# A change to a kernel

A Trainium2 kernel in raw Bass. Each change is traced through the code before it is run; then its result is given, and at the end why.

## The inputs

From the reference program:

~~~python
D_MODEL = 1024
BATCH = 1
SEQ = 512
DEPTH = 1
GRID_W = 64
CTX_LEN = 256
MIX_WIDTH = D_MODEL // 2
HEAD_DIM = 64
GQA_HEADS = MIX_WIDTH // HEAD_DIM
GQA_KV_HEADS = GQA_HEADS // 4
NA_HEADS = MIX_WIDTH // HEAD_DIM
NA_WIN_ROWS = 8
NA_WIN_COLS = 16
FOURIER_WIDTH = MIX_WIDTH
FOURIER_GROUPS = 4
FOURIER_GROUP_DIM = FOURIER_WIDTH // FOURIER_GROUPS
CONV_WIDTH = MIX_WIDTH
CONV_KERNEL = 31
N_BRANCHES = 4
N_EXPERTS = 16
N_EXPERT_GROUPS = 4
EXPERTS_PER_GROUP = N_EXPERTS // N_EXPERT_GROUPS
TOP_K = 2
EXPERT_FF = D_MODEL // 2
Q_BLOCK = 128
ROPE_THETA = 10000.0
EPS = 1e-6
ATTN_SCALE = HEAD_DIM ** -0.5
GQA_Q_WIDTH = GQA_HEADS * HEAD_DIM
GQA_KV_WIDTH = GQA_KV_HEADS * HEAD_DIM
NA_WIDTH = NA_HEADS * HEAD_DIM
PROJ_SIZES = (GQA_Q_WIDTH, GQA_KV_WIDTH, GQA_KV_WIDTH, NA_WIDTH, NA_WIDTH, NA_WIDTH,
              FOURIER_WIDTH, 2 * CONV_WIDTH, N_BRANCHES * D_MODEL)
PROJ_SPLITS = tuple(int(v) for v in np.cumsum(PROJ_SIZES)[:-1])
DEPTH_2 = 2
RET_HEADS = 4
def setup_inputs(seed=0):
    out = dict(first_inputs(seed))
    for name, value in second_inputs(seed + 1).items():
        if name != "x":
            out[name + "_2"] = value
    return out
def setup_inputs(seed=0):
    import zlib
    import numpy as np
    out = dict(_drawn_inputs(seed))
    spreads = {}
    factors = {'norm1_g': 3.274,
     'q_norm_g': 8.0,
     'k_norm_g': 8.0,
     'na_rpb': 8.0,
     'conv_b': 3.572,
     'conv_norm_g': 5.69,
     'attn_norm_w_2': 2.677,
     'ret_norm_w_2': 6.888,
     'dsa_kv_norm_w_2': 8.0,
     'final_norm_w_2': 2.669}
    for name, (base, spread) in spreads.items():
        noise = np.random.default_rng([zlib.crc32(name.encode()), seed]).standard_normal(out[name].shape)
        drawn = base * np.exp(spread * noise) if base else spread * noise
        out[name] = jnp.asarray(drawn.astype(out[name].dtype))
    for name, factor in factors.items():
        out[name] = (out[name] * factor).astype(out[name].dtype)
    return out
~~~

## The kernel

This version passes the check below. Parts that the changes do not touch are left out, as marked.

~~~python
from contextlib import ExitStack
import concourse.bass as bass
from concourse import mybir
import numpy as np
F32 = mybir.dt.float32
F32R = mybir.dt.float32r
I32 = mybir.dt.int32
ALU = mybir.AluOpType
ACT = mybir.ActivationFunctionType
AX = mybir.AxisListType
P = 128
D = 1024
S = 512
C = 256
HD = 64
NK = D // P
NT = S // P
NC = C // P
UN = 512
UK = UN // P
SCALE = HD ** -0.5
EPS = 1e-6
# ... lines 23 to 28 left out
NHEADS = 16
KEYS = S + C
NSEL = 128
TAKEN = -3.0e38
BIG_E = 1.0e30
WIN = 127
# ... lines 35 to 42 left out
class Tally:
# ... lines 44 to 46 left out
    def at(self, name, k=1):
        v = self.n.get(name, 0) + k
        for i, adds in self.frames:
            if adds.get(name, 0):
                v = i * adds[name] + v
        return v
    def next(self, name, k=1):
        v = self.at(name, k)
        self.skip(name, k)
        return v
    def skip(self, name, k=1):
        self.n[name] = self.n.get(name, 0) + k
    def loop(self, count, body):
        key = (self.key, self.loops)
        self.loops += 1
        before = dict(self.n)
# ... lines 63 to 70 left out
class Sems(dict):
    def __init__(self, nc, ctx):
        super().__init__()
        self.nc, self.ctx = nc, ctx
    def __missing__(self, name):
        self[name] = self.ctx.enter_context(self.nc.semaphore(name))
# ... lines 77 to 84 stand in the diff
        n += 16 * k if b == s else 0
        if name == upto:
            break
    return n
def program(nc, t, out, turns, only_first=False):
    ctx = ExitStack()
    with ctx:
        def sb(name, shape, dt=F32):
            return ctx.enter_context(nc.sbuf_tensor(name, shape, dt))
        def flat(ap):
            return ap.rearrange("p a b -> p (a b)")
        sems = Sems(nc, ctx)
        X = sb("X", [P, NT, D])
        BIG = sb("BIG", [P, NT * D])
# ... lines 99 to 101 left out
        WH = [sb(f"WH{i}", [P, UK, UN], F32R) for i in range(2)]
        WL = [sb(f"WL{i}", [P, UK, UN], F32R) for i in range(2)]
        ST = [sb(f"ST{i}", [P, UK, S]) for i in range(2)]
        G = sb("G", [P, NK, S])
        Z = sb("Z", [P, 4, S + 2 * PADT])
        F = sb("F", [P, 2, 512])
        AT = sb("AT", [P, 3 * KEYS])
        QS = [sb(f"QS{i}", [P, S]) for i in range(2)]
        KS = [sb(f"KS{i}", [P, KEYS]) for i in range(2)]
        VS = [sb(f"VS{i}", [P, KEYS // P, HD]) for i in range(2)]
        ES = [sb(f"ES{i}", [P, 14, 64]) for i in range(2)]
# ... lines 113 to 121 left out
        RNW = sb("RNW", [P, 256])
# ... lines 123 to 125 left out
        SM = sb("SM", [P, 4, 32])
# ... lines 127 to 132 left out
        BK = [BKP[:, i * 512:(i + 1) * 512] for i in range(4)]
        SC = ctx.enter_context(nc.psum_tensor("SCP", [P, 1024], F32))
        TP = ctx.enter_context(nc.psum_tensor("TPP", [P, 1024], F32))
        OB = [BK[0][:, 0:HD], BK[1][:, 0:HD]]
        OT = [BK[0][s * HD:(s + 1) * HD, :] for s in range(2)]
        SCS = [SC[:, :], BKP[:, 1024:2048]]
        qT_d = nc.dram_tensor("qT_scratch", (NHEADS, HD, S), F32).ap()
        kT_d = nc.dram_tensor("kT_scratch", (NHEADS, HD, KEYS), F32).ap()
        v_d = nc.dram_tensor("v_scratch", (NHEADS, KEYS, HD), F32).ap()
        yT_d = nc.dram_tensor("yT_scratch", (512, S), F32).ap()
        gate_d = nc.dram_tensor("gate_scratch", (4 * NK, P, S), F32).ap()
        rpb_d = nc.dram_tensor("rpb_scratch", (8 * 15, 64, WIN), F32).ap()
        xg_d = nc.dram_tensor("xg_scratch", (NTILE * SLOTS, D), F32).ap()
        y_d = nc.dram_tensor("y_scratch", (NTILE * SLOTS, D), F32).ap()
        XN = BIG[:].rearrange("p (t d) -> p t d", t=NT)
        BV = BIG[:].rearrange("p (k s) -> p k s", k=NK)
        cH = flat(aH[:]).rearrange("p (k s) -> p k s", k=NK)
        cL = flat(aL[:]).rearrange("p (k s) -> p k s", k=NK)
        CTX = [flat(ST[i][:])[:, 0:D] for i in range(2)]
        CTN = flat(G[:])[:, 0:2 * D].rearrange("p (t d) -> p t d", t=2)
# ... lines 153 to 166 stand in the diff
        VR = F[0:V_ALL, 0, 0:P]
        CWR = F[0:NTAP, 1, :]
        WR = Z[:, 0, 0:NK * NEXP].rearrange("p (k e) -> p k e", k=NK)
        RPB = Z[0:120, 1, 0:WIN]
        RC = flat(ES[1][:])[:, 0:256].rearrange("p (t d) -> p t d", t=NT)
        RS = flat(ES[1][:])[:, 256:512].rearrange("p (t d) -> p t d", t=NT)
        GQ, GK = flat(ES[1][:])[:, 512:576], flat(ES[1][:])[:, 576:640]
        KNW = flat(ES[1][:])[:, 512:640]
# ... lines 175 to 183 left out
        XB = flat(ES[0][:])[:, 0:S]
        UKW, UVW = flat(ES[0][:])[:, 0:256], flat(ES[0][:])[:, 256:512]
        CU, CT = G[:, 0:4, :], G[:, 4:8, :]
        ZF = flat(Z[:])
# ... lines 188 to 191 left out
        CKT, KIT = ZF[:, 0:512], ZF[:, 512:1024]
        SG = ZF[:, 1024:2048].rearrange("p (t c) -> p t c", t=NT)
        SEL, QI = G[:, 0:4, :], G[:, 4:8, :]
        IX = [SEL[:, tt, 0:(tt + 1) * P] for tt in range(NT)]
        RP = TM
# ... lines 197 to 224 left out
        BANKS = [f"bank_free{j}" for j in range(4)]
        @block.sync
        def _(sp):
            T = Tally(sp, turns, "sp", {})
            slot = [0]
            def unit(src, n=UN, paused=False):
                s = slot[0]
                slot[0] ^= 1
                sp.wait_ge(sems["w_lo"], T.next("w_lo"))
                if paused:
                    sp.sem_inc(sems["paused"], 1)
                sp.dma_start(W[s][:, :, 0:n], src.rearrange("(k p) n -> p k n", p=P)).then_inc(sems[f"w_landed{s}"], 16)
            def blk(w, col, n=UN, paused=False):
                for r in range(2):
                    unit(w[r * UN:(r + 1) * UN, bass.ds(col, n)], n, paused)
            def load(dst, src, name):
                sp.dma_start(dst, src).then_inc(sems[name], 16)
            def row(ap, n):
                return ap.rearrange("(o n) -> o n", o=1).to_broadcast([P, n])
            def pick(ap, l):
                return ap[bass.ds(l, 1)].rearrange("a k n -> (a k) n")
# ... lines 246 to 288 left out
            sp.wait_ge(sems["st_filled1"], 4)
# ... lines 290 to 296 left out
                sp.sem_inc(sems["paused"], 1)
                gate_unit(u, col)
            def heads(count, base, nk, bias=None, before=None, gates=None):
                def qk(h, s):
                    for r in range(2):
                        load(QS[s][r * HD:(r + 1) * HD, :], pick(qT_d, h), f"qk_landed{s}")
                        load(KS[s][r * HD:(r + 1) * HD, 0:nk], pick(kT_d, h)[:, 0:nk], f"qk_landed{s}")
# ... lines 304 to 314 left out
                def later(i):
# ... lines 316 to 319 left out
                        sp.sem_inc(sems["paused"], 1)
# ... lines 321 to 323 left out
                    for s in range(2):
                        if bias is None:
                            T.skip("head_nm", NT)
                        else:
                            sp.wait_ge(sems["head_nm"], T.next("head_nm", NT))
                            sp.sem_inc(sems["paused"], 1)
                            bias(i * 2 + (2 + s), s)
                        sp.wait_ge(sems["head_oe"], T.next("head_oe"))
                        sp.sem_inc(sems["paused"], 1)
                        values(i * 2 + (base + 2 + s), s)
                T.loop(count // 2 - 1, later)
                if gates is not None and base == 0:
                    for u in range(2):
                        next_gates(u, gates + 2048 + 256 * u)
                T.skip("head_lo", 2)
# ... lines 339 to 359 stand in the diff
                        sp.wait_ge(sems[f"st_written{b}"], T.next(f"st_written{b}", stored(STORES_2, b)))
                        sp.sem_inc(sems["paused"], 1)
                sp.wait_ge(sems["ret_oe"], T.next("ret_oe", NT))
                sp.sem_inc(sems["paused"], 1)
                if s == 0:
                    load(XB, t["k_dilbias"], "xb_landed")
            for s in range(2):
                sp.wait_ge(sems[f"st_written{s}"], T.at(f"st_written{s}", stored(STORES_1, s, "nv" if s else "kv")))
# ... lines 368 to 370 left out
            sp.wait_ge(sems["rpb_stored"], T.at("rpb_stored", 16 * 8))
            def na_bias(h, s):
                if isinstance(h, int) and h == 0:
                    sp.wait_ge(sems["xg_zeroed"], T.next("xg_zeroed", 16 * NTILE))
                for rr in range(2):
                    src = bass.AP(rpb_d.tensor, h * (15 * 64 * WIN) + ((1 - rr) * 64 * WIN + 63),
# ... lines 377 to 391 left out
            sp.wait_ge(sems["st_written0"], T.next("st_written0", stored(STORES_1, 0)))
# ... lines 393 to 406 left out
            def experts_weights():
# ... lines 408 to 417 left out
                for m, (n, p) in enumerate(UNITS):
# ... lines 419 to 425 left out
                    if p < 4:
                        src = pick(t["w_expert_gu"][0], e)[p * 256:(p + 1) * 256, :]
                    else:
                        src = pick(t["w_expert_down"][0], e)[(p - 4) * 256:(p - 3) * 256, :]
# ... lines 430 to 443 left out
            def layer(l):
                w2 = pick(t["w_in_2"], l)
                blk(w2, 1408)
                sp.wait_ge(sems["es_free"], T.next("es_free"))
                sp.sem_inc(sems["paused"], 1)
                load(TC, t["k_retc"], "lay_landed")
                load(TS, t["k_rets"], "lay_landed")
                load(UKW, pick(t["dsa_w_uk_2"], l), "lay_landed")
                load(UVW, pick(t["dsa_w_uv_2"], l), "lay_landed")
# ... lines 453 to 464 stand in the diff
                blk(wo, UN)
                def chunk(c):
                    blk(pick(t["w_up_2"], l), c * UN)
                    for hf in range(2):
                        unit(t["w_down_2"][bass.ds(l, 1), bass.ds(c * UN, UN), hf * UN:(hf + 1) * UN]
                             .rearrange("a k n -> (a k) n"))
                sp.sem_inc(sems["paused"], 1)
# ... lines 472 to 475 left out
            for i in range(NT):
                sp.wait_ge(sems["out_ready"], T.next("out_ready"))
                sp.dma_start(out[0, i * P:(i + 1) * P, :], XN[:, i, :]).then_inc(sems["out_written"], 16)
            sp.wait_ge(sems["out_written"], T.next("out_written", 16 * NT))
        @block.gpsimd
        def _(pool):
# ... lines 482 to 488 left out
            def store(seq, name, dmas):
                s = [b for n, b, _ in seq if n == name][0]
                assert len(dmas) == [k for n, _, k in seq if n == name][0], name
                pool.wait_ge(sems[f"st_filled{s}"], T.next(f"st_filled{s}"))
                pool.sem_inc(sems["paused"], 1)
                for dst, src in dmas:
                    pool.dma_start(dst, src).then_inc(sems[f"st_written{s}"], 16)
            def qk(dst, s, b0=0, nb=4):
                return [(dst[2 * b:2 * b + 2].rearrange("h d s -> (h d) s"), STB[s][:, b0 + b, 0:dst.shape[2]])
                        for b in range(nb)]
            def vv(dst, s, nt):
                nh = dst.shape[0]
                return [(dst[:, i * P:(i + 1) * P, :].rearrange("h p d -> p h d"),
                         ST[s][:, i, 0:nh * HD].rearrange("p (h d) -> p h d", h=nh)) for i in range(nt)]
# ... lines 503 to 526 left out
            for i in range(NT):
                pool.wait_ge(sems["h2_ready"], i + 1)
                for k in range(2):
                    pool.indirect_dma_start(xg_d, bass.IndirectOffsetOnAxis(ap=SLOT[:, 2 * i + k:2 * i + k + 1], axis=0),
                                            XN[:, i, :], None).then_inc(sems["xg_written"], 16)
            pool.wait_ge(sems["y_stored0"], 16 * ((NTILE + 1) // 2))
            pool.wait_ge(sems["y_stored1"], 16 * (NTILE // 2))
            for i in range(NT):
                for k, dst in enumerate((XN, Y2)):
                    pool.indirect_dma_start(dst[:, i, :], None, y_d,
# ... lines 537 to 547 stand in the diff
                T.loop(2, layer)
            for s in range(2 if only_first else 3):
                pool.wait_ge(sems[f"st_written{s}"],
                             stored(STORES_1, s) + (0 if only_first else 2 * stored(STORES_2, s)))
# ... lines 552 to 554 left out
        def _(pe):
# ... lines 556 to 585 left out
            def blk(act, form, n=UN, nj=4, ready=None):
                unit(act, 0, form, n, True, False, nj, ready)
                unit(act, 4, form, n, False, True, nj, ready)
            def turn(name, src, nt, nk):
                for k in range(nk):
                    if k >= 2:
                        pe.wait_ge(sems[name + "_free"], T.next(name + "_free"))
                    for i in range(nt):
                        c0 = (k % 2) * 512 + i * P
                        mm = pe.transpose(TP[:, c0:c0 + P], src(i, k), IDN[:])
                    mm.then_inc(sems[name + "_tr"], 1)
                pe.wait_ge(sems[name + "_free"], T.next(name + "_free", min(2, nk)))
# ... lines 598 to 631 left out
            pe.wait_ge(sems["tm_ready"], T.next("tm_ready"))
# ... lines 633 to 636 left out
            pe.wait_ge(sems["tm_ready"], T.next("tm_ready"))
# ... lines 638 to 640 left out
            pe.wait_ge(sems["tm_ready"], T.next("tm_ready"))
# ... lines 642 to 662 left out
            def gates(n):
                u, j, half = n // 4, n % 4 // 2, n % 2
# ... lines 665 to 675 left out
            def attend(count, loads, keys, PTB, read, beside=None):
                chunks = lambda n: range(0, keys(n % NT), 512)
                def scores(n):
# ... lines 679 to 681 left out
                    nk = keys(tt)
                    for c0 in range(0, nk, 512):
                        c1 = min(nk, c0 + 512)
# ... lines 685 to 691 stand in the diff
                    pe.wait_ge(sems["head_pn"], T.next("head_pn"))
                    for c, c0 in enumerate(chunks(n)):
                        pe.wait_ge(sems["head_ptc"], T.next("head_ptc:free"))
                        bank = (n if len(chunks(n)) == 1 else c) % 2 * 512
                        for k0 in range(c0, min(c0 + 512, keys(n % NT)), P):
                            mm = pe.transpose(TP[:, bank + k0 - c0:bank + k0 - c0 + P], PR[n % 2][:, k0:k0 + P], IDN[:])
                        mm.then_inc(sems["head_pt"], 1)
                def values(s):
# ... lines 700 to 702 left out
                    pe.wait_ge(sems[f"head_landed{s}"], T.next(f"head_landed{s}", 16 * loads))
# ... lines 704 to 728 left out
                pe.sem_inc(sems["paused"], 1)
# ... lines 730 to 844 left out
            def layer(l):
                pe.wait_ge(sems["norm_xn"], T.next("norm_xn", NT))
                turn("norm", cols_of(XN), NT, NK)
                at = iter([(n, 1 + n // 8, n % 8) for n in range(24)])
                def index():
                    n, tt, ih = next(at)
                    nk = (tt + 1) * P
                    if n >= 2:
                        pe.wait_ge(sems["ix_act"], T.next("ix_act"))
                    p0 = (ih % 2) * HD
                    pe.matmul(SC[:, (n % 2) * 512:(n % 2) * 512 + nk],
                              QI[p0:p0 + HD, ih // 2, tt * P:(tt + 1) * P], KIT[p0:p0 + HD, 0:nk],
                              start=True, stop=True).then_inc(sems["ix_pe"], 1)
                def indexed(u):
                    def go(j):
                        index()
# ... lines 861 to 915 stand in the diff
                turn("norm", cols_of(XN), NT, 2)
                pe.wait_ge(sems["norm_lo"], T.next("norm_lo", 2))
# ... lines 918 to 926 left out
                pe.sem_inc(sems["paused"], 1)
# ... lines 928 to 931 left out
        def _(act):
# ... lines 933 to 941 left out
            def unit(evac=None, more=True):
                if more:
                    hi()
                T.skip("gemm_done:out", 4)
                if evac is not None:
                    T.skip("gemm_done:out", -4)
                    evac()
                    T.skip("gemm_done:out", 4)
            def blk(evac=None, more=True):
                unit()
                unit(evac, more)
                for b in BANKS:
                    T.skip(b)
# ... lines 955 to 976 left out
            def sink(name, nk, dst, w=S):
                for k in range(nk):
                    act.wait_ge(sems[name + "_tr"], T.next(name + "_tr"))
                    act.activation(dst(k), TP[:, (k % 2) * 512:(k % 2) * 512 + w], ACT.Copy).then_inc(
                        sems[name + "_free"], 1)
                act.wait_ge(sems[name + "_free"], T.next(name + "_free", nk))
# ... lines 983 to 1030 left out
            act.sem_inc(sems["st_filled1"], 1)
# ... lines 1032 to 1046 left out
            act.sem_inc(sems["st_filled0"], 1)
# ... lines 1048 to 1101 left out
                act.sem_inc(sems["paused"], 1)
# ... lines 1103 to 1113 left out
            def skip_banks():
                for b in BANKS:
                    T.skip(b)
# ... lines 1117 to 1208 left out
            def layer(l):
# ... lines 1210 to 1213 left out
                at = iter([(n, 1 + n // 8) for n in range(24)])
                def relu():
# ... lines 1216 to 1220 left out
                    act.activation(F[:, n % 2, 0:nk], SC[:, (n % 2) * 512:(n % 2) * 512 + nk], ACT.Relu).then_inc(
                        sems["ix_act"], 1)
                def indexed(u):
                    def go(j):
                        relu()
                        if j == 3 and IXTURNS[u] == 5:
                            relu()
                    return go
                def index_kw():
                    for j in range(4):
                        out(j)
                        act.activation(TM[:, j, 0:64], BK[j][:, 0:64], ACT.Copy)
                        act.activation(TM[:, j, 64:128], BK[j][:, 0:64], ACT.Copy)
                        act.activation(WIX[:, j, :], BK[j][:, 64:72], ACT.Copy,
                                       scale=8 ** -0.5 * 64 ** -0.5).then_inc(sems[BANKS[j]], 1)
                    act.wait_ge(sems[BANKS[3]], T.at(BANKS[3]))
                    act.sem_inc(sems["ki_out"], 1)
# ... lines 1238 to 1244 stand in the diff
                    act.sem_inc(sems["st_filled1"], 1)
                def gemm(evac, mid=None, more=True):
                    unit()
                    if mid:
                        mid()
                    unit(evac, more)
                    for b in BANKS:
                        T.skip(b)
                def relus(u):
                    def go():
# ... lines 1255 to 1282 stand in the diff
                gemm(copies(lambda j: ST[1][:, j, :], UN, 4, "st_filled1"), None, False)
                act.wait_ge(sems["sel_done"], T.next("sel_done"))
# ... lines 1285 to 1293 left out
                def chunk(c, more=True):
                    def relu():
                        for j in range(5):
                            if j < 4:
                                out(j)
                                act.activation(G[:, j, :], BK[j], ACT.Relu).then_inc(sems["e_sig"], 1)
# ... lines 1300 to 1307 left out
                act.sem_inc(sems["paused"], 1)
                T.loop(FF // UN - 1, chunk)
                chunk(FF // UN - 1, False)
            def begin2(name):
                s = [b for n, b, _ in STORES_2 if n == name][0]
                act.wait_ge(sems[f"st_written{s}"], T.next(f"st_written{s}", held[s]))
                held[s] = 16 * [k for n, _, k in STORES_2 if n == name][0]
# ... lines 1315 to 1322 left out
        def _(v):
# ... lines 1324 to 1328 left out
            def link(ins):
                ins.then_inc(sems[link_sem], 1)
                v.wait_ge(sems[link_sem], T.next(link_sem))
# ... lines 1332 to 1337 left out
            def unit(evac=None, more=True):
                if more:
                    lo()
                if evac is not None:
                    evac()
                T.skip("gemm_done:out", 4)
            def blk(evac=None, more=True):
                unit()
                unit(evac, more)
                skip_banks()
            def skip_banks():
                for b in BANKS:
                    T.skip(b)
            def out(j):
                v.wait_ge(sems["gemm_done"], T.at("gemm_done:out", j + 1))
            def rsqrt(y, m, work):
                link(v.tensor_scalar(y.bitcast(I32), m.bitcast(I32), -0.5, float(0x5F3759DF), ALU.mult, ALU.add))
                for _ in range(3):
                    link(v.scalar_tensor_tensor(work, m, -0.5, y, ALU.mult, ALU.mult))
                    link(v.tensor_tensor(work, work, y, ALU.mult))
                    link(v.scalar_tensor_tensor(y, work, 1.5, y, ALU.add, ALU.mult))
# ... lines 1359 to 1440 left out
            v.wait_ge(sems["tm_in"], T.next("tm_in"))
            rms(heads4(TM[:, 0:NC, 0:P]), NC, 2, GK)
            v.sem_inc(sems["tm_ready"], 1)
# ... lines 1444 to 1446 left out
            v.wait_ge(sems["tm_in"], T.next("tm_in"))
# ... lines 1448 to 1452 left out
            v.sem_inc(sems["tm_ready"], 1)
            blk()
            v.wait_ge(sems["tm_in"], T.next("tm_in"))
            rms(heads4(TM[:, :, 0:P]), NT, 2, GK)
            rope(heads4(TM[:, :, 0:P]), NT, 2)
            v.sem_inc(sems["tm_ready"], 1)
            for _ in range(4):
                blk()
            def conv_in():
                for j in range(4):
                    out(j)
                    v.tensor_tensor(Z[:, j, PADT:PADT + S], BK[j], CT[:, j, :], ALU.mult).then_inc(sems[BANKS[j]], 1)
                v.wait_ge(sems[BANKS[3]], T.at(BANKS[3]))
            v.wait_ge(sems["rpb_stored"], T.at("rpb_stored", 16 * 8))
            link(v.memset(Z[:], 0.0))
            blk(conv_in, False)
            def attend(count, keys, bias, put_out, load_incs, other=None, beside=None):
                def remainders(s):
# ... lines 1471 to 1477 stand in the diff
                    if n % NT == 0 and load_incs:
                        v.wait_ge(sems[f"bias_landed{n // NT}"], T.next(f"bias_landed{n // NT}", load_incs))
# ... lines 1480 to 1483 left out
                    else:
                        v.sem_inc(sems["paused"], 1)
# ... lines 1486 to 1525 left out
                v.sem_inc(sems["paused"], 1)
# ... lines 1527 to 1532 left out
                def go(i, s):
                    v.tensor_copy(ST[b][s * HD:(s + 1) * HD, bass.ds(i, 1), :].rearrange("p a q -> p (a q)"),
                                  OT[s]).then_inc(sems["head_oe"], 1)
# ... lines 1536 to 1567 left out
                    v.sem_inc(sems["paused"], 1)
# ... lines 1569 to 1572 left out
            v.wait_ge(sems["st_written0"], T.at("st_written0", stored(STORES_1, 0, "fourier")))
# ... lines 1574 to 1822 left out
            def layer(l):
# ... lines 1824 to 1827 left out
                v.wait_ge(sems["lay_landed"], T.next("lay_landed", 16 * 6))
                at = iter([(n, 1 + n // 8, n % 8) for n in range(24)])
                def index(count):
                    for _ in range(count):
                        n, tt, ih = next(at)
                        nk = (tt + 1) * P
                        v.wait_ge(sems["ix_act"], T.next("ix_act"))
                        w = WIX[:, tt, ih:ih + 1]
                        if ih == 0:
                            ins = v.tensor_scalar(IX[tt], F[:, n % 2, 0:nk], w, None, ALU.mult)
                        else:
# ... lines 1839 to 1844 stand in the diff
                    for r in range(n):
                        v.sem_inc(sems["paused"], 1)
                        link(v.max(TOP[:], IX[tt]))
                        v.sem_inc(sems["paused"], 1)
                        link(v.match_replace(IX[tt], TOP[:], IX[tt], TAKEN))
                def selected(tt):
                    link(v.tensor_scalar(IX[tt], IX[tt], 0.5 * TAKEN, NEG, ALU.is_gt, ALU.mult))
                def rotated():
# ... lines 1853 to 1864 left out
                    v.sem_inc(sems["tm_ready"], 1)
                    index(2)
                def ret_gate():
                    for j in range(4):
                        index(1)
# ... lines 1870 to 1875 stand in the diff
                blk()
# ... lines 1877 to 1931 stand in the diff
                        link(add_max(sb[:, 0:nk], sc[:, 0:nk], src(tt, nk), most))
                    return go
                def to_split(k0):
                    def go(i, s):
                        part = lambda ap: ap[s * HD:(s + 1) * HD, bass.ds(i + k0, 1), :].rearrange("p a q -> p (a q)")
                        link(v.tensor_copy(part(hH), OT[s]))
                        v.tensor_tensor(part(hL), OT[s], part(hH).bitcast(F32), ALU.subtract).then_inc(sems["head_oe"], 1)
# ... lines 1939 to 1945 stand in the diff
                split("norm", 2, hH[:], hL[:], None)
                blk(add_x(0, False))
                blk(add_x(1, False, "x5"))
                link(v.tensor_copy(AF[:, 3, :], VT[:, bass.ds(l * 8 + V_MLP, 8)]))
                normed("norm", lambda i: X[:, i, :], XN, NT)
# ... lines 1951 to 1959 left out
                v.sem_inc(sems["paused"], 1)
# ... lines 1961 to 2025 left out
~~~

## The check

Each version is built for the chip and then run in the instruction-level simulator with its race detector on. The run must end, and the outputs must be finite and agree with the reference within bounds. A version can fail by a data race, a semaphore race, a deadlock, NaN or inf, wrong values, a read of memory that it has not written, or a refusal by the build. The simulator fills memory that was never written with NaN and refuses most reads of bytes that still belong to an earlier tile. The race detector takes semaphore waits and drains, with what follows from them, as order. Queue order serves between TensorE's matmuls and transposes, except in the row-tile case below; on another engine it does not order a compute instruction's write after an earlier compute instruction's read, whatever the distance. It also counts as data races, when nothing orders them, two engines on one PSUM bank and 32-partition quadrant, reads included; two matmuls from different row tiles of one tiling mode into one bank and quadrant; and two Pool instructions in which different Q7 cores both read or both write the same 16 partitions, the cores being counted from each operand's start partition. A wait on an engine's compute instruction covers its earlier compute instructions. Most reads of SBUF or PSUM bytes last written under another tensor's name are refused, padding included.

## Change 1, to the kernel above

~~~diff
--- before.py
+++ after.py
@@ -77,8 +77,10 @@
         return self[name]
 STORES_1 = [("ctx_kv", 0, 2 + 2 * NC), ("ctx_nk", 1, 4), ("ctx_nv", 0, NC), ("nk", 0, 4), ("q", 1, 4),
             ("nq", 1, 4), ("kv", 0, 2 + 2 * NT), ("nv", 1, NT), ("fourier", 0, 1)]
-STORES_2 = [("rv", 1, NT), ("rqk", 0, 4), ("dk", 2, 4), ("sqk", 0, 4), ("sv", 1, NT), ("dq", 0, 4), ("dv", 1, NT)]
+STORES_2 = [("sqk", 0, 4), ("sv", 1, NT), ("rv", 1, NT), ("rqk", 0, 4), ("dk", 2, 4), ("dq", 0, 4), ("dv", 1, NT)]
 IXTURNS = [4, 5, 5, 5, 5]
+TOP_2 = [2, 2, 1, 2, 1, 2, 2, 1, 2, 1]
+TOP_3 = [1] * 12 + [2] * 2
 def stored(seq, s, upto=None):
     n = 0
     for name, b, k in seq:
@@ -153,14 +155,16 @@
         TM = AT[:, 0:NT * 512].rearrange("p (t c) -> p t c", t=NT)
         T1, T2 = G[:, 0:4, :], G[:, 4:8, :]
         U1, U2 = BV[:, 0:4, :], BV[:, 4:8, :]
-        STB = [ST[0][:], ST[1][:], BV[:, 0:4, :]]
+        STB = [ST[0][:], ST[1][:], XN[:, :, 256:768]]
+        RPR = G[:, 4:8, :]
+        OBR = [TP[:, 0:HD], TP[:, 512:512 + HD]]
         PR = [AT[:, b * KEYS:(b + 1) * KEYS] for b in range(2)]
         SB = [AT[:, 2 * KEYS:3 * KEYS], flat(W[1][:, 2:4, :])[:, 0:KEYS]]
         PTB_1 = [(W[0][:], W[1][:, 0:2, :]), (BV[:, 0:4, :], BV[:, 4:6, :])]
         PTB_2 = [(W[0][:],), (XN[:, :, 256:768],)]
         QX = [flat(WH[s][:])[:, 0:S] for s in range(2)]
         KX = [flat(WH[s][:])[:, S:S + KEYS] for s in range(2)]
-        KL = [flat(WH[s][:])[0:HD, S + KEYS:S + 2 * KEYS] for s in range(2)]
+        KL = [flat(WH[s][:])[:, S + KEYS:S + 2 * KEYS] for s in range(2)]
         MW = [W[0][:], W[1][:], G[:, 4:8, :], AT[:, 0:UK * UN].rearrange("p (k n) -> p k n", k=UK)]
         GB, GF = AT[:, 0:D], AT[:, D:2 * D]
         DG = AT[:, 2048:2304]
@@ -339,21 +343,16 @@
                 T.skip("head_nm", 2 * NT)
                 sp.wait_ge(sems["head_oe"], T.next("head_oe", 2))
                 sp.sem_inc(sems["paused"], 1)
-            def retention_heads():
-                def head(h, s):
-                    load(QS[s][0:HD, :], pick(qT_d, h), f"head_landed{s}")
-                    load(KS[s][0:HD, 0:S], pick(kT_d, h)[:, 0:S], f"head_landed{s}")
-                    load(VS[s][:, 0:NT, :], pick(v_d, h)[0:S, :].rearrange("(t p) d -> p t d", p=P), f"head_landed{s}")
-                    load(flat(ES[s][:])[:, 0:S], pick(t["k_decay"], h), f"head_landed{s}")
-                for s in range(2):
-                    sp.wait_ge(sems[f"st_written{s}"], T.at(f"st_written{s}", stored(STORES_2, s, "sv" if s else "sqk")))
-                    sp.sem_inc(sems["paused"], 1)
-                for s in range(2):
-                    head(s, s)
-                for s in range(2):
+            def retention_head(h, s):
+                if h < 2:
+                    sp.wait_ge(sems[f"st_written{s}"], T.at(f"st_written{s}", stored(STORES_2, s, "rv" if s else "rqk")))
+                else:
                     sp.wait_ge(sems["ret_oe"], T.next("ret_oe", NT))
-                    sp.sem_inc(sems["paused"], 1)
-                    head(2 + s, s)
+                sp.sem_inc(sems["paused"], 1)
+                load(QS[s][0:HD, :], pick(qT_d, h), f"head_landed{s}")
+                load(KS[s][0:HD, 0:S], pick(kT_d, h)[:, 0:S], f"head_landed{s}")
+                load(VS[s][:, 0:NT, :], pick(v_d, h)[0:S, :].rearrange("(t p) d -> p t d", p=P), f"head_landed{s}")
+                load(flat(ES[s][:])[:, 0:S], pick(t["k_decay"], h), f"head_landed{s}")
             def after_retention(s):
                 if s == 0:
                     for b in range(3):
@@ -453,12 +452,16 @@
                 load(KNW, t["dsa_kv_norm_w_2"][bass.ds(l, 1), :].to_broadcast([P, P]), "lay_landed")
                 load(RNW[:], t["ret_norm_w_2"].rearrange("l h d -> l (h d)")[bass.ds(l, 1), :].to_broadcast([P, 256]), "lay_landed")
                 blk(w2, 1920, 72)
+                blk(w2, 1024, 384)
                 blk(w2, 0, paused=True)
                 blk(w2, UN)
-                blk(w2, 1024, 384)
-                for b in (1, 0, 2):
-                    blk(w2, 1992 + b * UN)
-                retention_heads()
+                blk(w2, 1992 + UN)
+                blk(w2, 1992)
+                retention_head(1, 1)
+                retention_head(0, 0)
+                blk(w2, 1992 + 2 * UN)
+                retention_head(2, 0)
+                retention_head(3, 1)
                 heads(12, 4, S, before=after_retention)
                 wo = pick(t["w_out_2"], l)
                 blk(wo, 0)
@@ -537,11 +540,11 @@
                                             bass.IndirectOffsetOnAxis(ap=SLOT[:, 2 * i + k:2 * i + k + 1], axis=0),
                                             ).then_inc(sems[f"yc_landed{i}"], 16)
             def layer(l):
+                store(STORES_2, "sqk", qk(qT_d[4:8], 0, 0, 2) + qk(kT_d[4:8, :, 0:S], 0, 2, 2))
+                store(STORES_2, "sv", vv(v_d[4:8, 0:S, :], 1, NT))
                 store(STORES_2, "rv", vv(v_d[0:4, 0:S, :], 1, NT))
                 store(STORES_2, "rqk", qk(qT_d[0:4], 0, 0, 2) + qk(kT_d[0:4, :, 0:S], 0, 2, 2))
                 store(STORES_2, "dk", qk(kT_d[8:16, :, 0:S], 2))
-                store(STORES_2, "sqk", qk(qT_d[4:8], 0, 0, 2) + qk(kT_d[4:8, :, 0:S], 0, 2, 2))
-                store(STORES_2, "sv", vv(v_d[4:8, 0:S, :], 1, NT))
                 store(STORES_2, "dq", qk(qT_d[8:16], 0))
                 store(STORES_2, "dv", vv(v_d[8:16, 0:S, :], 1, NT))
             if not only_first:
@@ -685,7 +688,7 @@
                         dst = SCS[n % 2][:, c0:c1]
                         pe.matmul(dst, QX[s][:, tt * P:(tt + 1) * P], KX[s][:, c0:c1], start=True, stop=False,
                                   skip_group_check=True)
-                        mm = pe.matmul(dst, QX[s][0:HD, tt * P:(tt + 1) * P], KL[s][:, c0:c1], start=False, stop=True,
+                        mm = pe.matmul(dst, QX[s][:, tt * P:(tt + 1) * P], KL[s][:, c0:c1], start=False, stop=True,
                                        skip_group_check=True)
                     mm.then_inc(sems["head_s"], 1)
                 def turned(n):
@@ -861,55 +864,70 @@
                         if j == 3 and IXTURNS[u] == 5:
                             index()
                     return go
+                def latent_k():
+                    pe.wait_ge(sems["lay_landed"], T.next("lay_landed", 16 * 6))
+                    for b in range(2):
+                        mm = pe.matmul(TP[:, b * 512:(b + 1) * 512], UKW[:, b * P:(b + 1) * P], CKT, start=True, stop=True)
+                    mm.then_inc(sems["uk_pe"], 1)
+                def latent_v():
+                    pe.wait_ge(sems["uk_cp"], T.next("uk_cp"))
+                    for i in range(NT):
+                        mm = pe.matmul(TP[:, i * 256:(i + 1) * 256], CKT[:, i * P:(i + 1) * P], UVW,
+                                       start=True, stop=True, skip_group_check=True)
+                    mm.then_inc(sems["uk_pe"], 1)
+                def latent(j):
+                    indexed(2)(j)
+                    if j == 1:
+                        latent_k()
+                    if j == 3:
+                        latent_v()
+                def retention(u):
+                    def go(j):
+                        hd, part = (u * 4 + j) // 5, (u * 4 + j) % 5
+                        s = hd % 2
+                        if part == 0:
+                            pe.wait_ge(sems[f"head_landed{s}"], T.next(f"head_landed{s}", 64))
+                        if part < 2:
+                            for kt in (2 * part, 2 * part + 1):
+                                if part == 1:
+                                    pe.wait_ge(sems["ret_d"], T.next("ret_d"))
+                                pe.matmul(SC[:, (kt % 2) * 512:(kt % 2) * 512 + S - kt * P], KS[s][0:HD, kt * P:(kt + 1) * P],
+                                          QS[s][0:HD, kt * P:S], start=True, stop=True,
+                                          skip_group_check=True).then_inc(sems["ret_s"], 1)
+                            return
+                        if part == 2:
+                            pe.wait_ge(sems["ret_d"], T.next("ret_d", 2))
+                        for tt in ((0, 1), (2,), (3,))[part - 2]:
+                            if hd or tt >= 2:
+                                pe.wait_ge(sems["ret_oe"], T.next("ret_oe"))
+                            for kt in range(tt + 1):
+                                mm = pe.matmul(OBR[tt % 2], RPR[:, kt, (tt - kt) * P:(tt - kt + 1) * P],
+                                               VS[s][:, kt, :], start=kt == 0, stop=kt == tt, skip_group_check=True)
+                            mm.then_inc(sems["ret_o"], 1)
+                    return go
                 blk(h, "F", ready="norm_lo")
                 blk(h, "T", 72)
-                unit(h, 0, "T", UN, True, False)
+                unit(h, 0, "T", 384, True, False)
                 pe.wait_ge(sems["ki_out"], T.next("ki_out"))
                 turn("sink", cols_of(TM), NT, 1)
-                unit(h, 4, "T", UN, False, True, each=indexed(0))
+                unit(h, 4, "T", 384, False, True, each=indexed(0))
                 unit(h, 0, "T", UN, True, False, each=indexed(1))
-                unit(h, 4, "T", UN, False, True, each=indexed(2))
+                pe.wait_ge(sems["tm_ready"], T.next("tm_ready"))
+                turn("sink", cols_of(TM), NT, 3)
+                unit(h, 4, "T", UN, False, True, each=latent)
+                unit(h, 0, "T", UN, True, False, each=indexed(3))
+                unit(h, 4, "T", UN, False, True, each=indexed(4))
+                pe.wait_ge(sems["uk_cp"], T.next("uk_cp"))
                 pe.wait_ge(sems["tm_ready"], T.next("tm_ready"))
                 turn("sink", cols_of(TM), NT, 4)
-                unit(h, 0, "T", 384, True, False, each=indexed(3))
-                unit(h, 4, "T", 384, False, True, each=indexed(4))
+                pe.wait_ge(sems["ix_act"], T.next("ix_act", 2))
                 unit(h, 0, "F", UN, True, False)
-                pe.wait_ge(sems["tm_ready"], T.next("tm_ready"))
-                turn("sink", cols_of(TM), NT, 3)
-                unit(h, 4, "F", UN, False, True)
-                pe.wait_ge(sems["lay_landed"], T.next("lay_landed", 16 * 6))
-                pe.wait_ge(sems["ix_act"], T.next("ix_act", 2))
-                for b in range(2):
-                    mm = pe.matmul(SC[:, b * 512:(b + 1) * 512], UKW[:, b * P:(b + 1) * P], CKT, start=True, stop=True)
-                for i in range(NT):
-                    mm = pe.matmul(TP[:, i * 256:(i + 1) * 256], CKT[:, i * P:(i + 1) * P], UVW,
-                                   start=True, stop=True, skip_group_check=True)
-                mm.then_inc(sems["uk_pe"], 1)
-                blk(h, "F")
-                blk(h, "T")
-                pe.wait_ge(sems["uk_cp"], T.next("uk_cp"))
-                def ret(i):
-                    for s in range(2):
-                        pe.wait_ge(sems[f"head_landed{s}"], T.next(f"head_landed{s}", 64))
-                        for kt in range(NT):
-                            if kt >= 2:
-                                pe.wait_ge(sems["ret_d"], T.next("ret_d"))
-                            bank = SC if kt % 2 == 0 else TP
-                            pe.matmul(bank[:, 0:S - kt * P], KS[s][0:HD, kt * P:(kt + 1) * P], QS[s][0:HD, kt * P:S],
-                                      start=True, stop=True, skip_group_check=True).then_inc(sems["ret_s"], 1)
-                        pe.wait_ge(sems["ret_d"], T.next("ret_d", 2))
-                        for tt in range(NT):
-                            if tt:
-                                pe.wait_ge(sems["ret_oe"], T.next("ret_oe"))
-                            for kt in range(tt + 1):
-                                mm = pe.matmul(OB[tt % 2], RP[:, kt, (tt - kt) * P:(tt - kt + 1) * P],
-                                               VS[s][:, kt, :], start=kt == 0, stop=kt == tt, skip_group_check=True)
-                            mm.then_inc(sems["ret_o"], 1)
-                        pe.wait_ge(sems["ret_oe"], T.next("ret_oe"))
-                for b in BANKS[:2]:
-                    pe.wait_ge(sems[b], T.at(b))
-                pe.sem_inc(sems["paused"], 1)
-                T.loop(2, ret)
+                unit(h, 4, "F", UN, False, True, each=retention(0))
+                unit(h, 0, "F", UN, True, False, each=retention(1))
+                unit(h, 4, "F", UN, False, True, each=retention(2))
+                unit(h, 0, "T", UN, True, False, each=retention(3))
+                unit(h, 4, "T", UN, False, True, each=retention(4))
+                pe.wait_ge(sems["ret_oe"], T.next("ret_oe", 2))
                 pe.wait_ge(sems["sel_done"], T.next("sel_done"))
                 attend(12, 1, lambda tt: (tt + 1) * P, PTB_2, "head_nm")
                 pe.wait_ge(sems["mix_ready"], T.next("mix_ready"))
@@ -1238,7 +1256,7 @@
                 def ret_vg():
                     for j in range(4):
                         out(j)
-                        indexed(2)(j)
+                        indexed(4)(j)
                         act.activation(ST[1][:, j, 0:256], BK[j][:, 0:256], ACT.Copy)
                         act.activation(SG[:, j, :], BK[j][:, 256:512], ACT.Sigmoid).then_inc(sems["sg_sig"], 1)
                     act.wait_ge(sems["sg_sig"], T.next("sg_sig", 4))
@@ -1255,28 +1273,32 @@
                         for j in range(4):
                             indexed(u)(j)
                     return go
-                def latent():
+                def latent_out(s, dst, src):
+                    act.wait_ge(sems["uk_pe"], T.next("uk_pe"))
+                    act.activation(dst, src, ACT.Copy).then_inc(sems["uk_cp"], 1)
+                    act.wait_ge(sems["uk_cp"], T.next("uk_cp"))
+                    act.sem_inc(sems[f"st_filled{s}"], 1)
+                def latent(j):
+                    if j == 2:
+                        latent_out(0, ST[0][:, 2:4, :], TP[:].rearrange("p (k s) -> p k s", k=2))
+                    indexed(2)(j)
+                def latent_in():
+                    relus(1)()
                     begin2("sqk")
                     sink("sink", 3, lambda k: ST[0][:, k, :] if k < 2 else CKT)
                 gemm(copies(lambda j: QI[:, j, :]))
                 gemm(index_kw)
-                gemm(copies(lambda j: TM[:, j, :], UN, 4, "tm_in", indexed(0)), lambda: sink("sink", 1, lambda k: KIT))
+                gemm(copies(lambda j: TM[:, j, 0:384], 384, 4, "tm_in", indexed(0)), lambda: sink("sink", 1, lambda k: KIT))
+                gemm(copies(lambda j: TM[:, j, :], UN, 4, "tm_in", latent), latent_in)
+                begin2("sv")
+                latent_out(1, ST[1][:, :, 0:256], TP[:].rearrange("p (t c) -> p t c", t=NT))
                 begin2("rv")
-                gemm(ret_vg, relus(1))
+                gemm(ret_vg, relus(3))
                 begin2("rqk")
                 sink("sink", 4, lambda k: ST[0][:, k, :])
                 act.sem_inc(sems["st_filled0"], 1)
-                gemm(copies(lambda j: TM[:, j, 0:384], 384, 4, "tm_in", indexed(4)), relus(3))
-                gemm(copies(lambda j: STB[2][:, j, :], UN, 4, "st_filled2"), latent)
-                begin2("sv")
-                act.wait_ge(sems["uk_pe"], T.next("uk_pe"))
-                act.activation(ST[0][:, 2:4, :], SC[:].rearrange("p (k s) -> p k s", k=2), ACT.Copy)
-                act.activation(ST[1][:, :, 0:256], TP[:].rearrange("p (t c) -> p t c", t=NT), ACT.Copy).then_inc(
-                    sems["uk_cp"], 1)
-                act.wait_ge(sems["uk_cp"], T.next("uk_cp"))
-                act.sem_inc(sems["st_filled0"], 1)
-                act.sem_inc(sems["st_filled1"], 1)
                 act.wait_ge(sems["ix_dve"], T.next("ix_dve", 2))
+                gemm(copies(lambda j: STB[2][:, j, :], UN, 4, "st_filled2"))
                 begin2("dq")
                 gemm(copies(lambda j: ST[0][:, j, :], UN, 4, "st_filled0"))
                 begin2("dv")
@@ -1471,7 +1493,7 @@
                     nk = keys(NT - 1)
                     v.wait_ge(sems["head_hi"], T.next("head_hi"))
                     v.tensor_tensor(QX[s][HD:P, :], QS[s][HD:P, :], QX[s][HD:P, :].bitcast(F32), ALU.subtract)
-                    v.tensor_tensor(KL[s][:, 0:nk], KS[s][0:HD, 0:nk], KX[s][0:HD, 0:nk].bitcast(F32),
+                    v.tensor_tensor(KL[s][:, 0:nk], KS[s][:, 0:nk], KX[s][:, 0:nk].bitcast(F32),
                                     ALU.subtract).then_inc(sems["head_lo"], 1)
                 def top(n, bias):
                     nk = keys(n % NT)
@@ -1839,6 +1861,8 @@
                             ins = v.scalar_tensor_tensor(IX[tt], F[:, n % 2, 0:nk], w, IX[tt], ALU.mult, ALU.add)
                         ins.then_inc(sems["ix_dve"], 1)
                         v.wait_ge(sems["ix_dve"], T.next("ix_dve"))
+                        if n >= 8:
+                            top_rounds(1, 1)
                         if ih == 7:
                             link(v.tensor_tensor(IX[tt][:, nk - P:nk], IX[tt][:, nk - P:nk], CM[:], ALU.add))
                 def top_rounds(tt, n):
@@ -1870,6 +1894,42 @@
                         v.wait_ge(sems["sg_sig"], T.next("sg_sig"))
                         v.tensor_tensor(SG[:, j, :], BK[j][:, 256:512], SG[:, j, :], ALU.mult).then_inc(sems[BANKS[j]], 1)
                     index(1)
+                def retained(q):
+                    hd, part = q // 5, q % 5
+                    s = hd % 2
+                    if part < 2:
+                        for kt in (2 * part, 2 * part + 1):
+                            n = S - kt * P
+                            v.wait_ge(sems["ret_s"], T.next("ret_s"))
+                            v.tensor_tensor(RPR[:, kt, 0:n], SC[:, (kt % 2) * 512:(kt % 2) * 512 + n], flat(ES[s][:])[:, 0:n],
+                                            ALU.mult).then_inc(sems["ret_d"], 1)
+                        return
+                    for tt in ((0, 1), (2,), (3,))[part - 2]:
+                        v.wait_ge(sems["ret_o"], T.next("ret_o"))
+                        v.tensor_copy(XN[:, tt, hd * HD:(hd + 1) * HD], OBR[tt % 2]).then_inc(sems["ret_oe"], 1)
+                def retention_norm(q):
+                    o4 = XN[:, :, 0:256].rearrange("p t (h d) -> p t h d", h=4)
+                    sq = flat(T2)[:, 0:NT * 256].rearrange("p (t h d) -> p t h d", t=NT, h=4)
+                    st = lambda r: SM[:, r, 0:16].rearrange("p (t h) -> p t h", t=NT)
+                    bc = lambda r: st(r).unsqueeze(3).to_broadcast([P, NT, 4, HD])
+                    if q == 0:
+                        link(v.tensor_reduce(st(0), o4, AX.X, ALU.add))
+                    elif q == 1:
+                        link(v.tensor_scalar(SM[:, 1, 0:16], SM[:, 0, 0:16], 1.0 / HD, None, ALU.mult))
+                        link(v.tensor_tensor(o4, o4, bc(1), ALU.subtract))
+                    elif q == 2:
+                        link(v.tensor_tensor(sq, o4, o4, ALU.mult))
+                    elif q == 3:
+                        link(v.tensor_reduce(st(0), sq, AX.X, ALU.add))
+                    elif q == 4:
+                        link(v.tensor_scalar(SM[:, 1, 0:16], SM[:, 0, 0:16], 1.0 / HD, EPS, ALU.mult, ALU.add))
+                        rsqrt(SM[:, 2, 0:16], SM[:, 1, 0:16], SM[:, 3, 0:16])
+                    elif q == 5:
+                        link(v.tensor_tensor(o4, o4, bc(2), ALU.mult))
+                    elif q == 6:
+                        link(v.tensor_tensor(XN[:, :, 0:256], XN[:, :, 0:256], RNW[:].unsqueeze(1).to_broadcast([P, NT, 256]), ALU.mult))
+                    elif q == 7:
+                        link(v.tensor_tensor(XN[:, :, 0:256], XN[:, :, 0:256], SG, ALU.mult))
                 v.tensor_copy(SEL[:, 0, 0:P], CM[:])
                 blk()
                 blk()
@@ -1877,55 +1937,34 @@
                 index(IXTURNS[0])
                 v.wait_ge(sems["tm_in"], T.next("tm_in"))
                 unit()
+                index(1)
+                rms(TM[:, :, 256:384].unsqueeze(2), NT, 1, KNW, P, U2)
+                v.sem_inc(sems["tm_ready"], 1)
+                index(IXTURNS[1] - 1)
+                unit()
+                skip_banks()
+                index(IXTURNS[2])
+                v.wait_ge(sems["tm_in"], T.next("tm_in"))
+                unit()
                 rotated()
                 unit(ret_gate)
                 skip_banks()
-                unit()
-                index(IXTURNS[3])
-                unit()
-                skip_banks()
-                index(IXTURNS[4])
-                v.wait_ge(sems["tm_in"], T.next("tm_in"))
-                rms(TM[:, :, 256:384].unsqueeze(2), NT, 1, KNW, P, U2)
-                v.sem_inc(sems["tm_ready"], 1)
-                for tt in range(1, NT):
-                    for half in range(2):
-                        unit(None, tt < NT - 1 or half == 0)
-                        top_rounds(tt, NSEL // 16)
-                    skip_banks()
-                    selected(tt)
+                selected(1)
+                for u in range(6):
+                    unit(None, u < 5)
+                    for j in range(4):
+                        q = u * 4 + j
+                        if u:
+                            retained(q - 4)
+                        top_rounds(2, TOP_2[q]) if q < 10 else top_rounds(3, TOP_3[q - 10])
+                        if q == 9:
+                            selected(2)
+                    if u % 2:
+                        skip_banks()
+                selected(3)
                 v.sem_inc(sems["sel_done"], 1)
-                v.wait_ge(sems["st_written2"], T.next("st_written2", stored(STORES_2, 2)))
-                def ret(i):
-                    for s in range(2):
-                        for kt in range(NT):
-                            n = S - kt * P
-                            v.wait_ge(sems["ret_s"], T.next("ret_s"))
-                            bank = SC if kt % 2 == 0 else TP
-                            v.tensor_tensor(RP[:, kt, 0:n], bank[:, 0:n], flat(ES[s][:])[:, 0:n], ALU.mult).then_inc(
-                                sems["ret_d"], 1)
-                        for tt in range(NT):
-                            v.wait_ge(sems["ret_o"], T.next("ret_o"))
-                            v.tensor_copy(XN[:, tt, bass.ds(i * (2 * HD) + s * HD, HD)], OB[tt % 2]).then_inc(
-                                sems["ret_oe"], 1)
-                v.sem_inc(sems["paused"], 1)
-                T.loop(2, ret)
                 T.skip("ret_oe", 4 * NT)
                 v.wait_ge(sems["ret_oe"], T.at("ret_oe", 0))
-                o4 = XN[:, :, 0:256].rearrange("p t (h d) -> p t h d", h=4)
-                sq = flat(T2)[:, 0:NT * 256].rearrange("p (t h d) -> p t h d", t=NT, h=4)
-                st = lambda r: SM[:, r, 0:16].rearrange("p (t h) -> p t h", t=NT)
-                bc = lambda r: st(r).unsqueeze(3).to_broadcast([P, NT, 4, HD])
-                link(v.tensor_reduce(st(0), o4, AX.X, ALU.add))
-                link(v.tensor_scalar(SM[:, 1, 0:16], SM[:, 0, 0:16], 1.0 / HD, None, ALU.mult))
-                link(v.tensor_tensor(o4, o4, bc(1), ALU.subtract))
-                link(v.tensor_tensor(sq, o4, o4, ALU.mult))
-                link(v.tensor_reduce(st(0), sq, AX.X, ALU.add))
-                link(v.tensor_scalar(SM[:, 1, 0:16], SM[:, 0, 0:16], 1.0 / HD, EPS, ALU.mult, ALU.add))
-                rsqrt(SM[:, 2, 0:16], SM[:, 1, 0:16], SM[:, 3, 0:16])
-                link(v.tensor_tensor(o4, o4, bc(2), ALU.mult))
-                link(v.tensor_tensor(XN[:, :, 0:256], XN[:, :, 0:256], RNW[:].unsqueeze(1).to_broadcast([P, NT, 256]), ALU.mult))
-                link(v.tensor_tensor(XN[:, :, 0:256], XN[:, :, 0:256], SG, ALU.mult))
                 def biased(src):
                     def go(s, tt, sc, sb, most):
                         nk = (tt + 1) * P
@@ -1939,7 +1978,8 @@
                     return go
                 v.wait_ge(sems["xb_landed"], T.next("xb_landed", 16))
                 attend(12, lambda tt: (tt + 1) * P, biased(lambda tt, nk: SEL[:, tt, 0:nk]), to_split(2), 0,
-                       biased(lambda tt, nk: XB[:, S - nk:S]))
+                       biased(lambda tt, nk: XB[:, S - nk:S]),
+                       lambda i, n: retention_norm(n) if isinstance(i, int) and i == 0 else None)
                 v.sem_inc(sems["mix_ready"], 1)
                 lo()
                 v.sem_inc(sems["es_free"], 1)
~~~

### Trace

1. Hunks in order.
- `STORES_2` is reordered to sqk, sv, rv, rqk, dk, dq, dv. `TOP_2` and `TOP_3` are added.
- `STB[2]` moves to `XN[:, :, 256:768]`. `RPR` is G[:,4:8], `OBR` sits in both TP banks, and `KL` spans 128 partitions.
- SP gets `retention_head`, a new weight order, and head loads between blocks.
- Pool stores follow the new order.
- PE's second score matmul uses all rows. It gains `latent_k`, `latent_v` and `retention`, and loses the `ret` loop.
- ACT gains `latent_out`, `latent`, `latent_in` and a new gemm order.
- DVE's remainder is full height. `index` gains top rounds, and `retained` and `retention_norm` are added. The old `ret`, the `st_written2` wait and the norm block leave.

2. Does the taller KL change the scores wrongly? KX holds K-hi in both halves, and QX holds Q-hi then Q-lo. The second matmul formerly added Qhi·Klo and now adds Qlo·Klo too, a finer product. `load(KS[s][r * HD:(r + 1) * HD, 0:nk]` fills both halves, and the first matmul already read all of KX. KL is written whole before `head_lo`. The operands start at partition 0 in one quadrant.

3. Weight order. SP loads QI (1408), KW (1920), S (1024, 384 wide), R (0), V (512), K (1992+512), Q (1992), D (1992+1024). PE runs F, T72, T384, T, T, F, F, T. ACT evacuates QI, index_kw, TM 384, TM 512, ret_vg, STB[2], ST[0], ST[1]. The three lists match.

4. Index turns. `IXTURNS` sums to 24. DVE runs 4, then 1+4, then 5, then rotated, then ret_gate with 4+1. Part of `rotated` is left out. It ended in `index(2)` before, and the old total 4+r+5+5+5=24 gives r=5. The new sum is also 24. PE and ACT put turns 0 to 4 in S1, R0, R1, V0, V1, matching DVE.

5. Top rounds. `if n >= 8: top_rounds(1, 1)` runs for n=8..23, which is 16 rounds. n=0..7 is tt=1, and its mask is added at n=7, so IX[1] is complete first. TOP_2 sums to 16 over q=0..9. TOP_3 has 14 entries with sum 16 over q=10..23. Each row block therefore gets 128 values taken as before, and `selected(2)` follows q=9.

6. Latent path. The three-column turn ends with all three `sink_free` waits, so CKT is written and TP is free. In R1, after j=1, PE issues `latent_k` and makes uk_pe 1. ACT copies TP at j=2 and makes uk_cp 1, and PE's `latent_v` at j=3 waits for it. Could this cycle? ACT at j=2 needs only PE's j=1 and j=2 work, which precedes the wait. uk_pe 2 feeds `latent_out(1, ...)`, and uk_cp 2 is waited on before the four-column turn reuses TP. `latent_v` puts two start matmuls in one bank, each complete alone, so cleared bits harm nothing. `lay_landed` is waited on with 16*6, and six loads exist.

7. Stores. ACT fills sqk, sv, rv, rqk, dk, dq, dv, and Pool stores in that order. Each slot-0 or slot-1 store has 4 DMAs, so `held` sizes are 64 throughout. The `held` start is left out, but the first store of each slot keeps its size. `stored(.., "rv")` is 128 on slot 1 and `"rqk"` is 128 on slot 0. dv and dq cannot add early because `begin2` waits for the earlier landing first.

8. Do the decay loads trample ES tables? Head 1 writes ES[1], where KNW lives. TC and TS are defined on left-out lines. Its gate is rv written, which follows `ret_vg`. There `indexed(4)(0)` relus n=19, and the F buffer reuse needs the ix_dve of n=17. With the five turns in `rotated` and `index(2)` last, n=17 comes after its `tm_ready`, so table reads are done. Head 0 writes ES[0], where UKW and UVW were read by matmuls before the transposes that fed rqk. Ordered.

9. Deadlock across SP, PE and DVE. Two W slots mean unit k needs the split of unit k-2. Q1 needs lo(K1), done at DVE u=0 before any `retained`. SP then waits for rv and rqk, both from ACT before K. PE needs head 0 in K1. D0 needs lo(Q0) at the start of u=1, and D1 needs lo(Q1) at the start of u=2. Head 2 is loaded after ret_oe 4, made at part 4 in u=2, and PE wants it at part 10 in unit Q1. Head 3 needs ret_oe 8, made at part 9, and is wanted at part 15. hi(Q1) follows K's evacuation and needs K1 only. The last parts, 16 to 19, fall in D1, whose lo is at u=4. No cycle appears.

10. Retention counts by hand. Head 0: kt 0 and 1 go unguarded into SC banks 0 and 1, freed by the two `ix_act` waits (22+2=24). kt 2 waits for ret_d 1, kt 3 for 2, and part 2 for 4. Outputs tt 0 and 1 are free, tt 2 waits for ret_oe 1 and tt 3 for 2. Head 1's tt 0 waits for 3, and so on through 14, then the final 2 give 16. An OBR bank is rewritten only after the copy two before it. RPR of the next head is written after its ret_s, which follows PE's earlier reads. QI's last read by PE precedes the first ret_s. All these matmuls start at row 0.

11. The removed `BANKS[:2]` wait guarded OB in BK banks, and OBR no longer uses them. What guards attend's BK writes? `after_retention(0)` waits for all three stores, dv included, hence for D's evacuation. The same wait keeps ACT's QX write in WH off D1's matmuls. The line that calls `before` is left out. It also protected QS in the old version.

12. The removed `st_written2` wait. DVE's retention writes XN columns 0:256 while dk is read from 256:768, so they are disjoint. PTB_2's second buffer does cover dk, and it is written only in attend, behind SP's wait on st_written2 in `after_retention`. Before the dk write, U1 and U2 scratch reads end before rotated's `tm_ready`, which PE awaits before K.

13. `retention_norm` has eight pieces, q=0..7, on `beside` with i==0. One pair of heads has 2*NT=8 steps. Whether the first pair reaches it with an integer i, and whether attend leaves SM rows alone between pieces, lies on left-out lines. T2 is free because DVE waited for all 16 ret_oe. SG and RNW stay until `es_free`, issued after attend. XN 0:256 is touched by no PTB buffer, and `mix_ready` follows the last piece.

14. Weighing. The counts, slots and banks close on the printed lines. The riskiest new access is the early load into ES[1], closed by `indexed(4)(j)` ahead of the rv copy together with the rv wait. Next comes the norm spread through attend, open only on unseen lines. The forecast is a pass, with wrong values from the spread norm as the leading alternative.

Verdict before the run: it passes the check (chance of passing: 75 in 100).

### Result

The version failed with a data race.

~~~text
RaceCondition: Single-core race (core 0)
READ(qT_scratch) without proper synchronization with prior op WRITE(qT_scratch) that updates st_written0 to 448, but this READ only waited on st_written0 >= 432. Both are SDMA packets (numbered per (queue, engine) ring, over the whole run, in the order their producers registered them): prior is packets on SWDGE queue 0 (qPoolDynamic) engines 0,1,2,3,4,5,6,7,8,9,10,11,12,13,14,15 (#122 on engine 0); current is packets on HWDGE queue of SP (qSPDynamicHW) engines 0,1,2,3,4,5,6,7,8,9,10,11,12,13,14,15 (#426 on engine 0): different DMA queues, and nothing but a waited semaphore orders packets acros [cut]
Prior Instruction I-1693 :  PL DMACopy out=[dt.float32@qT_scratch_set:[[512, 128], [1, 512]]] in=[dt.float32@ST0_set:[[2048, 128], [1, 512]]] queue=qPoolDynamic mode=Copy oob_is_err=True cce_op=AluOpType.bypass single_packet=False ant_dge_precooked=False  update:S[st_written0]+=16
Current Instruction I-1203 :  SP DMACopy out=[dt.float32@QS1_set:[[512, 64], [1, 512]]] in=[dt.float32@qT_scratch_set+32768:[[512, 64], [1, 512]]] queue=qSPDynamicHW mode=Copy oob_is_err=True cce_op=AluOpType.bypass single_packet=False ant_dge_precooked=False  update:S[head_landed1]+=16
~~~

## Trying a fix

The read starts 32768 elements into qT_scratch, which is head 1 at 64 x 512 each, and fills QS1. Slot 0 of STORES_1 has 6+2+4+10+1 = 23 DMAs, or 368; sqk brings st_written0 to 432, and the first rqk DMA, which holds heads 0 and 1, to 448. All of rqk needs 496. The message is cut after the queue explanation. The change replaced the two waits before both old heads by one wait per head, and retention_head(1, 1) runs first with only the rv wait on st_written1. Its q and k come from slot 0. Head 0 has the mirror need, v from rv, met through call order. A repair can supply both full counts before either head; waiting inside `if h < 2` does so.

~~~diff
--- before.py
+++ after.py
@@ -346,5 +346,7 @@
             def retention_head(h, s):
                 if h < 2:
-                    sp.wait_ge(sems[f"st_written{s}"], T.at(f"st_written{s}", stored(STORES_2, s, "rv" if s else "rqk")))
+                    for b in range(2):
+                        sp.wait_ge(sems[f"st_written{b}"], T.at(f"st_written{b}", stored(STORES_2, b, "rv" if b else "rqk")))
+                        sp.sem_inc(sems["paused"], 1)
                 else:
                     sp.wait_ge(sems["ret_oe"], T.next("ret_oe", NT))
~~~

Both initial heads now wait for st_written0 to reach 496 in the first layer and for rv on st_written1, so q, k and v have all landed. Heads 2 and 3 follow in SP order. No new cycle arises: head 0 already waited for rqk before the next weight load. T.at leaves the tallies unchanged. The remaining risk is a hidden second fault, chiefly the norm spread through attend or scratch use on left-out lines. Chance of passing: 73 in 100.

The patched version passed the check.

The run confirms that waiting for both stores before the first two heads closes the race, and the check reports no second fault behind it; the patched version was not run on a chip. The patch cures the fault. Head 1's loads can no longer start before "rqk" has landed, so that overlap is given up. For head 0 both waits are already met when it is called. The added `paused` increments were not tested alone, so no run shows that they are needed.

## Why change 1 failed

The deciding rule comes from the Trainium skill's page "DMA: Bandwidth & Descriptors": a DMA that reads what an earlier DMA wrote needs that DMA's full completion count, because neither queue nor engine orders the two. Before the change, a loop over both slots stood ahead of any `head(s, s)` and supplied both counts. A chip could therefore read stale Q and K in the failing version (not run).

The trace in hindsight. Step 9 wrote "SP then waits for rv and rqk, both from ACT before K." Both waits exist, but the step treated the two calls as one wait and tested only for a cycle. Between the two waits stand all of head 1's loads. Step 8 had even written "Its gate is rv written", but asked only whether ES[1] was free, not who writes the `qT_d` and `kT_d` rows that the same function loads. Step 7 computed the thresholds 128 and 128 correctly without matching each threshold to the tensor it covers.

The printed code showed it: `store(STORES_2, "rqk", ...)` has `qT_d[0:4]` and `kT_d[0:4, :, 0:S]` on slot 0. Step 14 is where a false sentence stands: "The counts, slots and banks close on the printed lines." The count that head 1's `qT_d` and `kT_d` loads need on `st_written0` was missing. The step ranked the ES[1] load as the riskiest access, closed it only for that buffer, and the forecast was a pass. The patched version keeps the new call order and puts the joint wait back.

To carry over. When a joint wait on several semaphores is split per buffer and the calls are reordered, list each load's source tensor and its writing store, and check that the store's semaphore has been waited on, up to that store's full count, before that load. A slot index shared by the destination and a semaphore does not show that the semaphore covers the source.
